# A change to a kernel

A Trainium2 kernel in raw Bass. Each change is traced through the code before it is run; then its result is given, and at the end why.

## The inputs

From the reference program:

~~~python
D_MODEL = 1024
BATCH = 1
SEQ = 1024
DEPTH = 1
DEC_BATCH = 8
DEC_SEQ = 8
PAST_LEN = 4096
PAGE_SIZE = 128
HEAD_DIM = 64
DILATED_GROUPS = ((128, 1), (512, 4), (2048, 16))
N_GROUPS = 3
H_A = 4
H_B = 4
D_A = N_GROUPS * H_A * HEAD_DIM
D_A_OUT = H_A * HEAD_DIM
D_B = H_B * HEAD_DIM
D_FF = 2816
CONV_W = 3
ROPE_THETA = 10000.0
EPS = 1e-6
Q_BLOCK = 128
SB_BIAS_INIT = -8.0
D_IN = 3 * D_A + 3 * D_B + 2 * D_MODEL
SPLITS = (D_A, 2 * D_A, 3 * D_A, 3 * D_A + D_B, 3 * D_A + 2 * D_B, 3 * D_A + 3 * D_B)
kernel_name = "hybrid_dilated_stickbreak_decoder_step"
_drawn_inputs = setup_inputs
def setup_inputs(seed: int = 0) -> dict:
    key = jax.random.key(seed)
    ks = jax.random.split(key, 24)
    f32 = jnp.float32
    def nrm(k, shape, scale):
        return jax.random.normal(k, shape, f32) * scale
    n_pages = PAST_LEN // PAGE_SIZE
    n_used = DEC_BATCH * n_pages
    n_pool = n_used + max(1, n_used // 4)
    perm = jax.random.permutation(ks[0], n_pool)
    page_table = perm[:n_used].reshape(DEC_BATCH, n_pages).astype(jnp.int32)
    win = [min(w, PAST_LEN) for (w, _) in DILATED_GROUPS]
    return {
        "x_prompt": nrm(ks[1], (BATCH, SEQ, D_MODEL), 1.0),
        "x_sample": nrm(ks[2], (DEC_BATCH, DEC_SEQ, D_MODEL), 1.0),
        "cache_kva1": nrm(ks[3], (DEPTH, DEC_BATCH, win[0], 2, H_A, HEAD_DIM), 1.0),
        "cache_kva2": nrm(ks[4], (DEPTH, DEC_BATCH, win[1], 2, H_A, HEAD_DIM), 1.0),
        "cache_kva3": nrm(ks[5], (DEPTH, DEC_BATCH, win[2], 2, H_A, HEAD_DIM), 1.0),
        "cache_kvb": nrm(ks[6], (DEPTH, n_pool, PAGE_SIZE, 2, H_B, HEAD_DIM), 1.0),
        "cache_conv": nrm(ks[7], (DEPTH, DEC_BATCH, CONV_W - 1, 2 * D_FF), 1.0),
        "page_table": page_table,
        "norm1_g": 1.0 + nrm(ks[8], (DEPTH, D_MODEL), 0.02),
        "w_in": nrm(ks[9], (DEPTH, D_MODEL, D_IN), D_MODEL ** -0.5),
        "b_gate": nrm(ks[10], (DEPTH, 2 * D_MODEL), 0.02),
        "w_proj_a": nrm(ks[11], (DEPTH, D_A_OUT, D_MODEL), D_A_OUT ** -0.5),
        "w_proj_b": nrm(ks[12], (DEPTH, D_B, D_MODEL), D_B ** -0.5),
        "w_o": nrm(ks[13], (DEPTH, D_MODEL, D_MODEL), D_MODEL ** -0.5),
        "norm2_g": 1.0 + nrm(ks[14], (DEPTH, D_MODEL), 0.02),
        "w_up": nrm(ks[15], (DEPTH, D_MODEL, 2 * D_FF), D_MODEL ** -0.5),
        "conv_w": nrm(ks[16], (DEPTH, CONV_W, 2 * D_FF), CONV_W ** -0.5),
        "conv_b": nrm(ks[17], (DEPTH, 2 * D_FF), 0.02),
        "w_down": nrm(ks[18], (DEPTH, D_FF, D_MODEL), D_FF ** -0.5),
        "sb_bias": SB_BIAS_INIT + nrm(ks[20], (DEPTH, H_B), 0.1),
        "norm_f_g": 1.0 + nrm(ks[19], (D_MODEL,), 0.02),
    }
def setup_inputs(seed=0):
    import zlib
    import numpy as np
    out = dict(_drawn_inputs(seed))
    spreads = {}
    factors = {'cache_kvb': 25.984,
     'norm1_g': 2.986,
     'b_gate': 8.0,
     'w_proj_b': 26.384,
     'norm2_g': 2.781,
     'conv_b': 3.682,
     'sb_bias': 64.0,
     'norm_f_g': 8.059}
    for name, (base, spread) in spreads.items():
        noise = np.random.default_rng([zlib.crc32(name.encode()), seed]).standard_normal(out[name].shape)
        drawn = base * np.exp(spread * noise) if base else spread * noise
        out[name] = __import__('jax').numpy.asarray(drawn.astype(out[name].dtype))
    for name, factor in factors.items():
        out[name] = (out[name] * factor).astype(out[name].dtype)
    return out
~~~

## The kernel

This version passes the check below. Parts that the changes do not touch are left out, as marked.

~~~python
from contextlib import ExitStack, contextmanager
import concourse.bass as bass
import numpy as np
from concourse import mybir
F32 = mybir.dt.float32
F32R = mybir.dt.float32r
I32 = mybir.dt.int32
ALU = mybir.AluOpType
ACT = mybir.ActivationFunctionType
AX = mybir.AxisListType
ds = bass.ds
P = 128
D = 1024
KD = D // P
SEQ = 1024
QT = SEQ // P
NB = 8
NS = 8
SROWS = NB * NS
ROWS = SEQ + SROWS
RT = QT + 1
HD = 64
PAST = 4096
PAGE = 128
PAGES = PAST // PAGE
NPOOL = 320
FF = 2816
FT = FF // P
# ... lines 29 to 32 left out
SCALE = HD ** -0.5
BIG = -1e30
# ... lines 35 to 40 left out
NKEY = NBLK * P + 3 * NS
def past_wait(eng, K):
    eng.sem_inc(K["passed"], 1)
# ... lines 44 to 51 left out
def shape_constants():
    pos = np.concatenate([np.arange(SEQ), np.tile(PAST + np.arange(NS), NB), np.zeros(P - SROWS)]).astype(np.float32)
    half = HD // 2
# ... lines 55 to 60 left out
    mask = np.full((P, 15, P), BIG, np.float32)
    for col, (g, kt) in enumerate(attention_keys(QT - 1)):
# ... lines 63 to 66 left out
    dec = np.full((P, NKEY), BIG, np.float32)
    for blk in range(NBLK):
# ... lines 69 to 72 left out
        ok = (delta >= 0) & (delta <= w) & (delta % dil == 0)
        dec[:, blk * P:(blk + 1) * P][ok] = 0.0
    for g, dil in enumerate(DILATIONS):
        delta = q[:, None] - np.arange(NS)[None, :]
        c0 = NBLK * P + NS * g
        dec[:, c0:c0 + NS][(delta >= 0) & (delta % dil == 0)] = 0.0
    later = (a[:, None] >= a[None, :]).astype(np.float32)
    strict = np.where(a[:, None] < a[None, :], 0.0, BIG).astype(np.float32)
    strict01 = (a[:, None] < a[None, :]).astype(np.float32)
    b, j = np.arange(SROWS)[:, None] // NS, np.arange(SROWS)[:, None] % NS
# ... lines 83 to 97 stand in the diff
        self.nc, self.ctx, self.stage, self.sems = nc, ctx, stage, []
    def sb(self, name, shape, dt=F32):
        return self.ctx.enter_context(self.nc.sbuf_tensor(f"{self.stage}_{name}", shape, dt))
    def psum(self, name, cols):
        return self.ctx.enter_context(self.nc.psum_tensor(f"{self.stage}_{name}", [P, cols], F32))
    def sem(self, name):
        self.sems.append(self.nc.alloc_semaphore(f"{self.stage}_{name}"))
        return self.sems[-1]
@contextmanager
def stage(nc, name):
# ... lines 108 to 112 left out
def rms_scale(act, dve, st, part):
# ... lines 114 to 119 left out
    dve.tensor_scalar(var[:, :], ss[:, :], 1.0 / D, EPS, ALU.mult, ALU.add).then_inc(st["var_ready"], 1)
# ... lines 121 to 123 left out
    dve.tensor_tensor(t1[:, :], r[:, :], r[:, :], ALU.mult).then_inc(step, 1)
    dve.wait_ge(step, 2)
    dve.tensor_tensor(t2[:, :], t1[:, :], var[:, :], ALU.mult).then_inc(step, 1)
    dve.wait_ge(step, 3)
    dve.tensor_scalar(t1[:, :], t2[:, :], -0.5, 1.5, ALU.mult, ALU.add).then_inc(step, 1)
    dve.wait_ge(step, 4)
    dve.tensor_tensor(st["rstd"][:, :], r[:, :], t1[:, :], ALU.mult).then_inc(step, 1)
    dve.wait_ge(step, 5)
def norm_buffers(s):
    st = {n: s.sb(n, [P, RT]) for n in ("ss", "var", "std", "r", "t1", "t2", "rstd")}
    st.update({n: s.sem(n) for n in ("ss_init", "ss_ready", "var_ready", "std_ready", "chain")})
    st["junk"] = s.sb("junk", [P, D])
    return st
def sum_squares(act, st, x, x_ready=None):
    act.wait_ge(st["ss_init"], 1)
    for t in range(RT):
        n = rows_of(t)
        if x_ready is not None:
            act.wait_ge(x_ready[t // 4], 16)
# ... lines 143 to 147 left out
def norm_transpose_stage(nc, K, name, x_dram, x, gain, hT_hi, hT_lo):
    with stage(nc, name) as s:
# ... lines 150 to 179 left out
        def _(dve):
# ... lines 181 to 184 left out
            def scale(t, u):
# ... lines 186 to 206 left out
        def _(pe):
            def turn(t, u):
                n = rows_of(t)
                pe.wait_ge(xn_ready, t + 1)
                for k in range(KD):
                    last = pe.transpose(tp[:, u * D + k * P:u * D + k * P + n], xn[0:n, u, k * P:(k + 1) * P],
                                        K["ident"][0:n, 0:n])
                last.then_inc(tp_ready, 1)
# ... lines 215 to 222 left out
def in_projection_stage(nc, K, a, hT_hi, hT_lo, zs, gs):
    with stage(nc, "inp") as s:
# ... lines 225 to 234 left out
        zbank = [ps[:, (7 - j) * 512:(8 - j) * 512] for j in range(3)]
        gbank = [ps[:, 0:1536], ps[:, 1536:3072]]
        raw_in, bg_in, hi_done, lo_done = (s.sem(n) for n in ("raw_in", "bg_in", "hi_done", "lo_done"))
        z_ready, rope_parts, rope_done, copy_done = (s.sem(n) for n in ("z_ready", "rope_parts", "rope_done", "copy_done"))
# ... lines 239 to 391 left out
        for part, c0 in enumerate((KA + 256 * g, VA + 256 * g)):
# ... lines 393 to 405 left out
        mask = s.sb("mask", [P, 15 * P])
# ... lines 407 to 409 left out
        oT = s.sb("oT", [P, 2, SEQ])
        sbank, tbank, obank = s.psum("sbank", 1024), s.psum("tbank", 1024), s.psum("obank", 1024)
        row_in = [s.sem(f"row_in{h}") for h in range(2)]
        mask_in, turned, s_ready, s_done, mx_done, nm_ready, exp_done = (s.sem(n) for n in (
            "mask_in", "turned", "s_ready", "s_done", "mx_done", "nm_ready", "exp_done"))
        read_out = [s.sem("act_read_out"), s.sem("dve_read_out")]
        o_ready, rden_ready, o_done, o_stored, copied = (s.sem(n) for n in ("o_ready", "rden_ready", "o_done", "o_stored", "copied"))
# ... lines 417 to 584 left out
            def values(n, w):
                hp, _, h = UNITS[n]
                e = t_at["p", n, w]
                pe.wait_ge(read_out[e % 2], e // 2 + 1)
                for j, (g, kt) in enumerate(keys[n][4 * w:4 * w + 4]):
                    last = pe.matmul(obank[:, n % 2 * 512:n % 2 * 512 + HD], pt[:, e % 2, j * P:j * P + P],
                                     vrow[:, hp, kt, g, h * HD:h * HD + HD], start=(w == 0 and j == 0),
                                     stop=(4 * w + j == len(keys[n]) - 1))
                if w == waves[n] - 1:
                    last.then_inc(o_ready, 1)
            def turn_out(p):
                out = bank(("o", p))
                pe.wait_ge(o_done, 2 * p + 2)
                pe.transpose(out[:, 0:P], on[:, p % 2, :], K["ident"][:, :]).then_inc(turned, 1)
# ... lines 599 to 617 left out
def prompt_stick_stage(nc, K, a, zs, oTd, extra_pool):
    with stage(nc, "ps") as s:
        qrow, krow, vrow = (s.sb(n, [P, QT, 256]) for n in ("qrow", "krow", "vrow"))
        qT, kT = s.sb("qT", [P, 2, SEQ]), s.sb("kT", [P, 2, SEQ])
        bias, strict, strict01 = s.sb("bias", [P, 4]), s.sb("strict", [P, P]), s.sb("strict01", [P, P])
        z, ex, sp_, aw = s.sb("z", [P, 3, 512]), s.sb("ex", [P, 2, 512]), s.sb("sp", [P, 2, 512]), s.sb("aw", [P, 2, 512])
        carry = s.sb("carry", [P, 2, 512])
        oT = s.sb("oT", [P, 2, SEQ])
        zbank, sbank, obank, tbank = (s.psum(n, 1024) for n in ("zbank", "sbank", "obank", "tbank"))
        rows_in, small_in, turned, moved = (s.sem(n) for n in ("rows_in", "small_in", "turned", "moved"))
        z_ready, z_done, abs_done, exp_done, ln_done, soft_done, sp_done = (s.sem(n) for n in (
            "z_ready", "z_done", "abs_done", "exp_done", "ln_done", "soft_done", "sp_done"))
        zeroed, carried, sum_ready, left, d_done, a_done, o_ready, o_done, o_stored = (s.sem(n) for n in (
            "zeroed", "carried", "sum_ready", "left", "d_done", "a_done", "o_ready", "o_done", "o_stored"))
        CHAINS = [(hp, h, qc) for hp in range(2) for h in range(2) for qc in range(2)]
        STEPS = [(c, kt) for c, (_, _, qc) in enumerate(CHAINS) for kt in range(4 * qc + 3, -1, -1)]
        M = len(STEPS)
        first = [m == 0 or STEPS[m - 1][0] != STEPS[m][0] for m in range(M)]
# ... lines 636 to 655 left out
            def soft(m):
                v, u, n = m % 3, m % 2, 512 - start[m]
                act.wait_ge(z_done, m + 1)
                if m >= 2:
                    act.wait_ge(soft_done, m - 1)
                act.activation(ex[:, u, 0:n], z[:, v, 0:n], ACT.Abs).then_inc(abs_done, 1)
                act.wait_ge(abs_done, m + 1)
                act.activation(ex[:, u, 0:n], ex[:, u, 0:n], ACT.Exp, scale=-1.0).then_inc(exp_done, 1)
                act.wait_ge(exp_done, m + 1)
                act.activation(ex[:, u, 0:n], ex[:, u, 0:n], ACT.Ln, bias=1.0).then_inc(ln_done, 1)
            def weights(m):
                n = 512 - start[m]
                act.wait_ge(d_done, m + 1)
                if m >= 2:
                    act.wait_ge(o_ready, m - 1)
                act.activation(aw[:, m % 2, 0:n], z[:, m % 3, 0:n], ACT.Exp).then_inc(a_done, 1)
# ... lines 672 to 689 left out
        def _(dve):
            dve.wait_ge(small_in, 48)
            def scores(m):
                v, n = m % 3, 512 - start[m]
                hp, h, _ = CHAINS[STEPS[m][0]]
                dve.wait_ge(z_ready, m + 1)
                if m >= 3:
                    dve.wait_ge(a_done, m - 2)
                hd = 2 * hp + h
                dve.tensor_scalar(z[:, v, 0:n], zbank[:, m % 2 * 512:m % 2 * 512 + n], SCALE, bias[:, hd:hd + 1],
                                  ALU.mult, ALU.add).then_inc(z_done, 1)
            def softplus(m):
                v, u, n = m % 3, m % 2, 512 - start[m]
                dve.wait_ge(ln_done, m + 1)
                if m >= 2:
                    dve.wait_ge(sum_ready, m - 1)
                    dve.wait_ge(carried, m - 1)
                dve.scalar_tensor_tensor(out=sp_[:, u, 0:n], in0=z[:, v, 0:n], scalar=0.0, in1=ex[:, u, 0:n],
                                         op0=ALU.max, op1=ALU.add).then_inc(soft_done, 1)
                dve.wait_ge(soft_done, m + 1)
                if diagonal[m]:
                    dve.tensor_tensor(sp_[:, u, 0:P], sp_[:, u, 0:P], strict01[:, :], ALU.mult).then_inc(sp_done, 1)
                    dve.wait_ge(sp_done, diagonals[m + 1])
# ... lines 713 to 726 left out
            def exponent(m):
                v, n = m % 3, 512 - start[m]
                dve.wait_ge(sum_ready, m + 1)
                dve.tensor_tensor(z[:, v, 0:n], z[:, v, 0:n], sbank[:, m % 2 * 512:m % 2 * 512 + n],
                                  ALU.subtract).then_inc(*((left, 1) if diagonal[m] else (d_done, 1)))
                if diagonal[m]:
                    dve.wait_ge(left, diagonals[m + 1])
                    dve.tensor_tensor(z[:, v, 0:P], z[:, v, 0:P], strict[:, :], ALU.add).then_inc(d_done, 1)
# ... lines 735 to 747 left out
        def _(pe):
# ... lines 749 to 757 left out
            def scores(m):
                c, kt = STEPS[m]
                hp, h, qc = CHAINS[c]
                part = slice(h * HD, h * HD + HD)
                if m >= 2:
                    pe.wait_ge(z_done, m - 1)
                pe.matmul(zbank[:, m % 2 * 512:m % 2 * 512 + 512 - start[m]], kT[part, hp, kt * P:kt * P + P],
                          qT[part, hp, qc * 512 + start[m]:qc * 512 + 512], start=True, stop=True).then_inc(z_ready, 1)
            def sums(m):
                n = 512 - start[m]
                out = sbank[:, m % 2 * 512:m % 2 * 512 + n]
                pe.wait_ge(soft_done, m + 1)
                if diagonal[m]:
                    pe.wait_ge(sp_done, diagonals[m + 1])
                if m >= 2:
                    pe.wait_ge(d_done, m - 1)
                if first[m]:
                    pe.matmul(out, K["later"][:, :], sp_[:, m % 2, 0:n], start=True, stop=True).then_inc(sum_ready, 1)
                    return
                pe.matmul(out, K["later"][:, :], sp_[:, m % 2, 0:n], start=True, stop=False)
                pe.wait_ge(carried, m)
                pe.matmul(out, K["ones"][:, :], carry[:, m % 2, start[m]:512], start=False, stop=True).then_inc(sum_ready, 1)
            def values(m):
                c, kt = STEPS[m]
                hp, h, _ = CHAINS[c]
                part = slice(h * HD, h * HD + HD)
                if first[m] and c >= 2:
                    pe.wait_ge(o_done, c - 1)
                pe.wait_ge(a_done, m + 1)
                col = (2 * hp + h) * HD
                pe.matmul(obank[part, c % 2 * 512 + start[m]:c % 2 * 512 + 512], vrow[:, kt, col:col + HD],
                          aw[:, m % 2, 0:512 - start[m]], start=first[m], stop=last_[m],
                          skip_group_check=True).then_inc(o_ready, 1)
# ... lines 791 to 799 left out
def sample_stage(nc, K, a, zs, keep):
    new = {
        "qpad": keep.sb("qpad", [P, 8, NB, 4 * NS]),
        "kT": keep.sb("kT", [P, 8, SROWS]),
        "sp": keep.sb("sp", [SROWS, NB, 4 * NS]),
        "aw": keep.sb("aw", [SROWS, NB, 4 * NS]),
        "v": keep.sb("v", [SROWS, 256]),
        "bias": keep.sb("bias", [P, 4 * NS]),
    }
    with stage(nc, "sa") as s:
        rows = s.sb("rows", [SROWS, ZC])
        bias4, own, own01 = s.sb("bias4", [P, 4]), s.sb("own", [SROWS, NB * 32]), s.sb("own01", [SROWS, NB * 32])
        z, ex = s.sb("z", [SROWS, NB * 32]), s.sb("ex", [SROWS, NB * 32])
        banks, zbank, sbank = s.psum("banks", 1024), s.psum("zbank", 512), s.psum("sbank", 512)
        rows_in, small_in, turned, zeroed, padded, kept, chain_a, chain_d, z_ready, sum_ready, bias_done = (
# ... lines 815 to 837 left out
        def _(dve):
            dve.memset(new["qpad"][:, :, :, :], 0.0).then_inc(zeroed, 1)
            dve.wait_ge(small_in, 48)
            dve.tensor_copy(new["bias"][:, :].rearrange("p (h i) -> p h i", i=NS),
                            bias4[:, :].unsqueeze(2).to_broadcast([P, 4, NS])).then_inc(bias_done, 1)
            dve.wait_ge(zeroed, 1)
            dve.wait_ge(turned, 2)
            for j in range(8):
                for h in range(2):
                    part, c = slice(h * HD, h * HD + HD), (2 * (j % 2) + h) * NS
                    dve.tensor_copy(new["qpad"][part, j, :, c:c + NS],
                                    banks[part, j * SROWS:(j + 1) * SROWS].rearrange("p (b i) -> p b i", i=NS)).then_inc(padded, 1)
            dve.tensor_copy(new["kT"][:, :, :].rearrange("p j c -> p (j c)"), banks[:, 512:1024]).then_inc(padded, 1)
            dve.tensor_copy(new["v"][:, :], rows[:, VB:VB + 256]).then_inc(kept, 1)
            dve.wait_ge(z_ready, 1)
            dve.wait_ge(bias_done, 1)
            dve.scalar_tensor_tensor(out=z[:, :].rearrange("p (b c) -> p b c", b=NB),
                                     in0=zbank[0:SROWS, 0:wide].rearrange("p (b c) -> p b c", b=NB), scalar=SCALE,
                                     in1=new["bias"][0:SROWS, :].unsqueeze(1).to_broadcast([SROWS, NB, 32]),
                                     op0=ALU.mult, op1=ALU.add).then_inc(chain_d, 1)
            dve.wait_ge(chain_a, 3)
            dve.scalar_tensor_tensor(out=ex[:, :], in0=z[:, :], scalar=0.0, in1=ex[:, :],
                                     op0=ALU.max, op1=ALU.add).then_inc(chain_d, 1)
            dve.wait_ge(chain_d, 2)
            dve.tensor_tensor(new["sp"][:, :, :].rearrange("p b c -> p (b c)"), ex[:, :], own01[:, :], ALU.mult).then_inc(chain_d, 1)
            dve.wait_ge(sum_ready, 1)
            dve.tensor_tensor(z[:, :], z[:, :], sbank[0:SROWS, 0:wide], ALU.subtract).then_inc(chain_d, 1)
            dve.wait_ge(chain_d, 4)
            dve.tensor_tensor(z[:, :], z[:, :], own[:, :], ALU.add).then_inc(chain_d, 1)
        @block.tensor
        def _(pe):
            pe.wait_ge(rows_in, 16)
            for which in range(2):
                for j in range(8):
                    c = col[which][j]
                    last = pe.transpose(banks[:, which * 512 + j * SROWS:which * 512 + (j + 1) * SROWS],
                                        rows[:, c:c + P], K["ident"][0:SROWS, 0:SROWS])
                last.then_inc(turned, 1)
            pe.wait_ge(padded, 17)
            for hp in range(2):
                last = pe.matmul(zbank[0:SROWS, 0:wide], new["kT"][:, 6 + hp, :],
                                 new["qpad"][:, 6 + hp, :, :].rearrange("p b c -> p (b c)"), start=(hp == 0), stop=(hp == 1))
            last.then_inc(z_ready, 1)
            pe.wait_ge(chain_d, 3)
            pe.matmul(sbank[0:SROWS, 0:wide], K["later"][0:SROWS, 0:SROWS],
                      new["sp"][:, :, :].rearrange("p b c -> p (b c)"), start=True, stop=True).then_inc(sum_ready, 1)
    return new
# ... lines 885 to 1127 stand in the diff
        kv = s.sb("kv", [P, 4, NBLK, 512])
        vnew = s.sb("vnew", [3 * NS, NB, 256])
        mask = s.sb("mask", [P, NKEY])
        kt = s.sb("kt", [P, 2, 4, P])
        sc, pr, pt = s.sb("sc", [P, NKEY]), s.sb("pr", [P, NKEY]), s.sb("pt", [P, 14, P])
        mx, nm, den, rden = (s.sb(n, [P, 1]) for n in ("mx", "nm", "den", "rden"))
        out = s.sb("out", [P, 256])
        oT = s.sb("oT", [P, 2, SROWS])
        sbank, tbank, obank, xbank = s.psum("sbank", 2048), s.psum("tbank", 1024), s.psum("obank", 512), s.psum("xbank", 512)
        kv_in = [s.sem(f"kv_in{i}") for i in range(4)]
        small_in, turned, s_ready, s_done, m_done, nm_ready, exp_done = (s.sem(n) for n in (
            "small_in", "turned", "s_ready", "s_done", "m_done", "nm_ready", "exp_done"))
        moved = [s.sem("act_moved"), s.sem("dve_moved")]
        o_ready, rden_ready, o_done, x_ready, x_done, o_stored = (s.sem(n) for n in (
# ... lines 1142 to 1146 left out
        def _(sp):
            sp.dma_start(mask[:, :], a["maskd"]).then_inc(small_in, 16)
            for g in range(3):
                sp.dma_start(vnew[g * NS:(g + 1) * NS, :, :],
                             zs[SEQ:ROWS, VA + g * 256:VA + g * 256 + 256].rearrange("(b i) c -> i b c", i=NS)).then_inc(small_in, 16)
            for b in range(NB):
                q = b % 4
                if b >= 4:
                    sp.wait_ge(o_ready, 1)
# ... lines 1156 to 1158 left out
            sp.wait_ge(x_done, 8)
            sp.dma_start(oTd[:, 0:2, SEQ:ROWS], oT[:, :, :]).then_inc(o_stored, 16)
            sp.wait_ge(o_stored, 16)
        def move(eng, r, f):
            u = f % 2
            eng.wait_ge(turned, r * RF + f + 1)
            wide = 512
            if f < 4 * KF:
                if f % KF == KF - 1:
                    wide = 256
                rows, dst = slice(0, P), kt[:, u, :, :].rearrange("p j c -> p (j c)")[:, 0:wide]
                src = tbank[:, u * 512:u * 512 + wide]
            else:
                j = 4 * (f - 4 * KF)
                n = min(4, 13 - j)
                rows, dst = slice(0, P), pt[:, j:j + n, :].rearrange("p j c -> p (j c)")
                src = tbank[:, u * 512:u * 512 + n * P]
# ... lines 1176 to 1190 left out
        def _(dve):
            dve.wait_ge(small_in, 64)
            for r in range(2):
# ... lines 1194 to 1212 left out
                for hp in range(2):
                    for h in range(2):
                        part, hd = slice(h * HD, h * HD + HD), 2 * hp + h
# ... lines 1216 to 1219 left out
        def _(pe):
            pairs = [(b, 2) for b in range(0, 12, 2)] + [(BLK1, 1)]
            def group(blk):
                return 1 if blk < BLK3 else 2 if blk < BLK1 else 0
            def bank(r, f):
# ... lines 1225 to 1238 left out
            def scores(r, q, i):
# ... lines 1240 to 1258 left out
            for r in range(2):
# ... lines 1260 to 1281 left out
                for q in range(4):
                    rows = slice(C * q, C * q + C)
                    for j in range(NBLK):
                        pe.matmul(obank[rows, 0:256], pt[:, j, rows], kv[:, q, j, 256:512], start=(j == 0), stop=False,
                                  tile_position=(0, C * q))
# ... lines 1287 to 1299 left out
        oT = s.sb("oT", [P, 4, ROWS])
        o_hi, o_lo = s.sb("o_hi", [P, 4, ROWS], F32R), s.sb("o_lo", [P, 4, ROWS], F32R)
        gate = s.sb("gate", [P, 2, ROWS])
        part = s.sb("part", [P, 2, ROWS])
# ... lines 1304 to 1413 left out
def ffn_stage(nc, K, a, o, h_hi, h_lo, x2, extra_pool):
    with stage(nc, "ff") as s:
# ... lines 1416 to 1419 left out
        before = s.sb("before", [P, 2 * FT, 2 * NB])
# ... lines 1421 to 1425 left out
        small_in, up_in, dn_in = s.sem("small_in"), s.sem("up_in"), s.sem("dn_in")
# ... lines 1427 to 1519 left out
        def _(dve):
# ... lines 1521 to 1556 left out
            def add(i):
# ... lines 1558 to 1648 left out
def program(nc, a, o, scratch):
    zs, gs, oTd = scratch["zs"], scratch["gs"], scratch["oTd"]
    with ExitStack() as ctx:
        s = Store(nc, ctx, "all")
        K = {}
# ... lines 1654 to 1656 left out
        k_in, K["passed"], copied = s.sem("k_in"), s.sem("passed"), s.sem("copied")
# ... lines 1658 to 1672 left out
        with ExitStack() as c1:
            new = sample_stage(nc, K, a, zs, Store(nc, c1, "new"))
# ... lines 1675 to 1689 left out
def kernel(**inputs):
    import concourse.bacc as bacc
    from concourse.bass_utils import run_bass_kernel_spmd as run
    def arr(name):
        return np.asarray(inputs[name])
    c = np.ascontiguousarray
    feeds = {
        "x": c(np.concatenate([arr("x_prompt").reshape(SEQ, D), arr("x_sample").reshape(SROWS, D)])),
        "norm1_g": arr("norm1_g").reshape(D), "w_in": arr("w_in").reshape(D, -1),
        "b_gate": c(arr("b_gate").reshape(2 * D // P, P).T),
        "w_proj_a": arr("w_proj_a").reshape(256, D), "w_proj_b": arr("w_proj_b").reshape(256, D),
# ... lines 1701 to 1707 stand in the diff
        "cache_conv": c(arr("cache_conv").reshape(NB * 2, 2 * FT, P).transpose(2, 1, 0)),
        **shape_constants(),
    }
    outs = {
        "y": (ROWS, D), "p1": (128, 512), "p2": (512, 512), "p3": (1024, 512), "pb": (SEQ, 512),
        "s1": (NB, 128, 512), "s2": (NB, 512, 512), "s3": (NB, 2048, 512), "sb": (SROWS, 512),
        "conv": (P, 2 * FT, 2 + 2 * NB),
    }
    nc = bacc.Bacc("TRN2", target_bir_lowering=False, num_devices=1)
# ... lines 1717 to 1737 left out
~~~

## The check

Each version is built for the chip and then run in the instruction-level simulator with its race detector on. The run must end, and the outputs must be finite and agree with the reference within bounds. A version can fail by a data race, a semaphore race, a deadlock, NaN or inf, wrong values, a read of memory that it has not written, or a refusal by the build. The simulator fills memory that was never written with NaN and refuses most reads of bytes that still belong to an earlier tile.

## Change 1, to the kernel above

~~~diff
--- before.py
+++ after.py
@@ -83,15 +83,17 @@
     col = np.arange(NB * 4 * NS)[None, :]
     own = np.zeros((P, NB * 4 * NS), np.float32)
     own[:SROWS] = (b == col // (4 * NS)) & (j < col % NS)
-    segment = np.ones((P, 4 * NS, PAGES), np.float32)
-    segment[:, :, 0] = 0.0
+    group, column = a // (4 * NS), a % (4 * NS)
+    same = column[:, None] == column[None, :]
+    after = (same & (group[:, None] > group[None, :])).astype(np.float32)
+    fold = (column[:, None] == np.arange(4 * NS)[None, :]).astype(np.float32)
     c = np.ascontiguousarray
     return {
         "ident": np.eye(P, dtype=np.float32), "later": later, "ones": np.ones((P, P), np.float32),
         "own01": own, "own": np.where(own > 0, 0.0, BIG).astype(np.float32),
         "strict": strict, "strict01": strict01,
         "cos": c(cos).reshape(P, RT * HD), "sin": c(sin).reshape(P, RT * HD),
-        "maskp": mask.reshape(P, 15 * P), "maskd": dec, "segment": segment.reshape(P, 4 * NS * PAGES),
+        "maskp": mask.reshape(P, 15 * P), "maskd": dec, "after": after, "every": same.astype(np.float32), "fold": fold,
     }
 class Store:
     def __init__(self, nc, ctx, stage):
@@ -885,243 +887,239 @@
 def sample_stick_stage(nc, K, a, zs, oTd, new):
     with stage(nc, "ss") as s:
         C = 4 * NS
-        W = C * PAGES
-        SLOTS = 2 * PAGES
-        pages = s.sb("pages", [P, SLOTS, 512])
+        HALF = PAGES // 2
+        STEPS = 2 * NB
+        SLOTS = 4
+        pages = s.sb("pages", [P, SLOTS * HALF, 512])
         table = s.sb("table", [1, NB * PAGES], I32)
-        segment = s.sb("segment", [P, W])
-        kt = s.sb("kt", [P, 2, 4, P])
-        z, ex = s.sb("z", [P, 2, W]), s.sb("ex", [P, W])
-        sp_ = s.sb("sp", [P, W + 1])
-        later_pages = s.sb("later_pages", [P, W])
-        aw, awn = s.sb("aw", [P, 2, PAGES, C]), s.sb("awn", [SROWS, 2, C])
-        out = s.sb("out", [C, 256])
+        bias, fold = s.sb("bias", [P, 1]), s.sb("fold", [P, C])
+        after, every = s.sb("after", [P, P]), s.sb("every", [P, P])
+        kt = s.sb("kt", [P, 2, 4, 512])
+        z, ex, sp_ = s.sb("z", [P, 2, 512]), s.sb("ex", [P, 2, 512]), s.sb("sp", [P, 2, 512])
+        suffix, aw = s.sb("suffix", [P, 2, 512]), s.sb("aw", [P, 2, 512])
+        awT = s.sb("awT", [P, 2, 4, P])
+        spread, total, nbias = s.sb("spread", [SROWS, NB, 4, C]), s.sb("total", [P, NB]), s.sb("nbias", [P, 2])
+        out = s.sb("out", [P, 256])
         oT = s.sb("oT", [P, 2, SROWS])
-        tbank, zbank, sbank, obank, xbank = s.psum("tbank", 1024), s.psum("zbank", 1024), s.psum("sbank", 1024), s.psum("obank", 512), s.psum("xbank", 512)
-        page_in = [[s.sem(f"page_in{u}{i}") for i in range(4)] for u in range(2)]
-        table_in, segment_in, turned, z_ready, z_done, ready0 = (s.sem(n) for n in ("table_in", "segment_in", "turned", "z_ready", "z_done", "ready0"))
-        moved = [s.sem("act_moved"), s.sem("dve_moved")]
-        abs_done, exp_done, ln_done, sp_done, scanned, sum_ready, d_done, a_done = (s.sem(n) for n in (
-            "abs_done", "exp_done", "ln_done", "sp_done", "scanned", "sum_ready", "d_done", "a_done"))
-        awn_done, o_ready, o_done, x_ready, x_done, o_stored = (s.sem(n) for n in ("awn_done", "o_ready", "o_done", "x_ready", "x_done", "o_stored"))
+        tbank, zbank, obank = s.psum("tbank", 1024), s.psum("zbank", 1024), s.psum("obank", 1024)
+        abank, xbank = s.psum("abank", 512), s.psum("xbank", 512)
+        page_in = [[s.sem(f"page_in{u}{g}") for g in range(4)] for u in range(SLOTS)]
+        table_in, small_in, spread_done, total_ready, total_done = (s.sem(n) for n in (
+            "table_in", "small_in", "spread_done", "total_ready", "total_done"))
+        turned, moved = s.sem("turned"), [s.sem("act_moved"), s.sem("dve_moved")]
+        z_ready, z_done, abs_done, exp_done, ln_done, sp_done, scanned, d_done = (s.sem(n) for n in (
+            "z_ready", "z_done", "abs_done", "exp_done", "ln_done", "sp_done", "scanned", "d_done"))
+        carry_ready, nbias_done, a_done, a_turned, a_moved, v_done = (s.sem(n) for n in (
+            "carry_ready", "nbias_done", "a_done", "a_turned", "a_moved", "v_done"))
+        o_done, x_ready, x_done, o_stored = (s.sem(n) for n in ("o_done", "x_ready", "x_done", "o_stored"))
         block = s.ctx.enter_context(nc.Block())
-        def load_pages(eng, first):
-            def load(b, u):
-                for i in range(first, 4, 2):
-                    with eng.Fori(0, 8) as j:
-                        page = eng.value_load(table[0:1, ds(b * PAGES + j + 8 * i, 1)], min_val=0, max_val=NPOOL - 1)
-                        eng.dma_start(pages[:, ds(j + (u * PAGES + 8 * i), 1), :],
-                                      a["pool"][ds(page, 1), :, :].rearrange("a p c -> p a c")).then_inc(page_in[u][i], 16)
-            load(0, 0)
-            load(1, 1)
-            with eng.Fori(1, NB // 2) as i:
-                for u in range(2):
-                    eng.wait_ge(o_ready, i * 2 + u - 1)
-                    past_wait(eng, K)
-                    load(i * 2 + u, u)
+        def load_pages(eng, groups):
+            for n in range(STEPS):
+                b, first = n // 2, HALF * (1 - n % 2)
+                u = n % SLOTS
+                if n >= SLOTS:
+                    eng.wait_ge(v_done, n - SLOTS + 1)
+                for g in groups:
+                    with eng.Fori(0, 4) as j:
+                        page = eng.value_load(table[0:1, ds(j + (b * PAGES + first + 4 * g), 1)], min_val=0, max_val=NPOOL - 1)
+                        eng.dma_start(pages[:, ds(j + (u * HALF + 4 * g), 1), :],
+                                      a["pool"][ds(page, 1), :, :].rearrange("a p c -> p a c")).then_inc(page_in[u][g], 16)
         @block.sync
         def _(sp):
             sp.dma_start(table[:, :], a["page_table"]).then_inc(table_in, 16)
-            sp.dma_start(segment[:, :], a["segment"]).then_inc(segment_in, 16)
+            sp.dma_start(bias[:, :], a["stick_bias"]).then_inc(small_in, 16)
+            sp.dma_start(fold[:, :], a["fold"]).then_inc(small_in, 16)
+            sp.dma_start(after[:, :], a["after"]).then_inc(small_in, 16)
+            sp.dma_start(every[:, :], a["every"]).then_inc(small_in, 16)
             sp.wait_ge(table_in, 16)
-            load_pages(sp, 0)
+            load_pages(sp, (0, 1))
             sp.wait_ge(x_done, 4 * NB)
             sp.dma_start(oTd[:, 2:4, SEQ:ROWS], oT[:, :, :]).then_inc(o_stored, 16)
             sp.wait_ge(o_stored, 16)
         @block.gpsimd
         def _(pool):
             pool.wait_ge(table_in, 16)
-            load_pages(pool, 1)
-        def move(eng, b, e):
+            load_pages(pool, (2, 3))
+        def move(eng, n, e):
             u = e % 2
-            eng.wait_ge(turned, b * 16 + e + 1)
-            src = tbank[:, u * 512:u * 512 + 512]
+            eng.wait_ge(turned, n * 8 + e + 1)
+            if n:
+                eng.wait_ge(z_ready, n)
+            dst, src = kt[:, u, e // 2, :], tbank[:, u * 512:u * 512 + 512]
             if u == 0:
-                eng.activation(kt[:, u, :, :].rearrange("p j c -> p (j c)"), src, ACT.Copy).then_inc(moved[0], 1)
+                eng.activation(dst, src, ACT.Copy).then_inc(moved[0], 1)
             else:
-                eng.tensor_copy(kt[:, u, :, :].rearrange("p j c -> p (j c)"), src).then_inc(moved[1], 1)
+                eng.tensor_copy(dst, src).then_inc(moved[1], 1)
         @block.scalar
         def _(act):
             act.preload_act_table_set(EXP_LN)
-            def soft(b, u):
-                act.wait_ge(z_done, b * 2 + 2)
-                if not isinstance(b, int) or b >= 1:
-                    act.wait_ge(sp_done, b)
-                act.activation(ex[:, :], z[:, u, :], ACT.Abs).then_inc(abs_done, 1)
-                act.wait_ge(abs_done, b + 1)
-                act.activation(ex[:, :], ex[:, :], ACT.Exp, scale=-1.0).then_inc(exp_done, 1)
-                act.wait_ge(exp_done, b + 1)
-                act.activation(ex[:, :], ex[:, :], ACT.Ln, bias=1.0).then_inc(ln_done, 1)
-            def weights(b, u):
-                act.wait_ge(d_done, b + 1)
-                if not isinstance(b, int) or b >= 2:
-                    act.wait_ge(o_ready, b - 1)
-                act.activation(aw[:, u, :, :].rearrange("p r c -> p c r"),
-                               z[:, u, :].rearrange("p (c r) -> p c r", c=C), ACT.Exp).then_inc(a_done, 1)
-            for e in range(0, 16, 2):
+            act.wait_ge(small_in, 64)
+            for e in range(0, 8, 2):
                 move(act, 0, e)
-            soft(0, 0)
-            def sequence(b, u):
-                for e in range(0, 8, 2):
-                    move(act, b + 1, e)
-                weights(b, u)
-                for e in range(8, 16, 2):
-                    move(act, b + 1, e)
-                soft(b + 1, 1 - u)
-            sequence(0, 0)
-            with act.Fori(0, NB // 2 - 1) as i:
-                sequence(i * 2 + 1, 1)
-                sequence(i * 2 + 2, 0)
-            weights(NB - 1, 1)
+            for n in range(STEPS):
+                u, more = n % 2, n + 1 < STEPS
+                if more:
+                    move(act, n + 1, 0)
+                act.wait_ge(z_ready, n + 1)
+                if n >= 2:
+                    act.wait_ge(sp_done, n - 1)
+                act.activation(ex[:, u, :], zbank[:, u * 512:u * 512 + 512], ACT.Abs, bias=bias[:, :], scale=SCALE).then_inc(abs_done, 1)
+                if more:
+                    move(act, n + 1, 2)
+                act.wait_ge(abs_done, n + 1)
+                act.activation(ex[:, u, :], ex[:, u, :], ACT.Exp, scale=-1.0).then_inc(exp_done, 1)
+                if more:
+                    move(act, n + 1, 4)
+                act.wait_ge(exp_done, n + 1)
+                act.activation(ex[:, u, :], ex[:, u, :], ACT.Ln, bias=1.0).then_inc(ln_done, 1)
+                if more:
+                    move(act, n + 1, 6)
+                act.wait_ge(d_done, n + 1)
+                act.wait_ge(nbias_done, n + 1)
+                if n >= 2:
+                    act.wait_ge(a_turned, n - 1)
+                act.activation(aw[:, u, :], z[:, u, :], ACT.Exp, bias=nbias[:, u:u + 1]).then_inc(a_done, 1)
         @block.vector
         def _(dve):
-            dve.memset(sp_[:, 0:1], 0.0).then_inc(ready0, 1)
-            dve.wait_ge(segment_in, 16)
-            dve.wait_ge(ready0, 1)
-            def scores(b, u, half):
-                dve.wait_ge(z_ready, b * 2 + half + 1)
-                if not isinstance(b, int) or b >= 2:
-                    dve.wait_ge(a_done, b - 1)
-                r = (1 - half) * (PAGES // 2)
-                dve.scalar_tensor_tensor(
-                    out=z[:, u, :].rearrange("p (c r) -> p c r", c=C)[:, :, r:r + PAGES // 2],
-                    in0=zbank[:, half * 512:half * 512 + 512].rearrange("p (r c) -> p c r", c=C), scalar=SCALE,
-                    in1=new["bias"][:, :].unsqueeze(2).to_broadcast([P, C, PAGES // 2]),
-                    op0=ALU.mult, op1=ALU.add).then_inc(z_done, 1)
-            def softplus(b, u):
-                dve.wait_ge(ln_done, b + 1)
-                if not isinstance(b, int) or b >= 1:
-                    dve.wait_ge(sum_ready, b)
-                dve.scalar_tensor_tensor(out=sp_[:, 1:W + 1], in0=z[:, u, :], scalar=0.0, in1=ex[:, :],
-                                         op0=ALU.max, op1=ALU.add).then_inc(sp_done, 1)
-                dve.wait_ge(sp_done, b + 1)
-                dve.tensor_tensor_scan(out=later_pages[:, :], data0=sp_[:, 0:W], data1=segment[:, :], initial=0.0,
-                                       op0=ALU.add, op1=ALU.mult).then_inc(scanned, 1)
-            def exponent(b, u):
-                dve.wait_ge(sum_ready, b + 1)
-                dve.tensor_tensor(z[:, u, :], z[:, u, :], sbank[:, :], ALU.subtract).then_inc(d_done, 1)
-            def keep_new(b, u):
-                if not isinstance(b, int) or b >= 2:
-                    dve.wait_ge(o_ready, b - 1)
-                dve.tensor_copy(awn[:, u, :], new["aw"][:, ds(b, 1), :].rearrange("p a c -> p (a c)")).then_inc(awn_done, 1)
+            dve.tensor_copy(spread[:, :, :, :], new["sp"][:, :, :].unsqueeze(2).to_broadcast([SROWS, NB, 4, C])).then_inc(spread_done, 1)
+            dve.wait_ge(small_in, 64)
+            dve.wait_ge(total_ready, 1)
+            dve.tensor_copy(total[:, :], xbank[:, 256:256 + NB]).then_inc(total_done, 1)
+            dve.wait_ge(total_done, 1)
+            for e in range(1, 8, 2):
+                move(dve, 0, e)
             def read_out(b):
-                dve.wait_ge(o_ready, b + 1)
-                if not isinstance(b, int) or b >= 1:
+                dve.wait_ge(v_done, 2 * b + 2)
+                if b:
                     dve.wait_ge(x_ready, b)
-                dve.tensor_copy(out[:, :], obank[0:C, 0:256]).then_inc(o_done, 1)
+                dve.tensor_copy(out[:, :], obank[:, b % 2 * 512:b % 2 * 512 + 256]).then_inc(o_done, 1)
             def place(b):
                 dve.wait_ge(x_ready, b + 1)
                 for hp in range(2):
                     for h in range(2):
                         part, c = slice(h * HD, h * HD + HD), hp * C + (2 * hp + h) * NS
-                        dve.tensor_copy(oT[part, hp, ds(b * NS, NS)], xbank[part, c:c + NS]).then_inc(x_done, 1)
-            for half in range(2):
-                for e in range(8 * half + 1, 8 * half + 8, 2):
-                    move(dve, 0, e)
-                scores(0, 0, half)
-            def sequence(b, u, place_last=True):
-                softplus(b, u)
-                for e in range(1, 8, 2):
-                    move(dve, b + 1, e)
-                scores(b + 1, 1 - u, 0)
-                keep_new(b, u)
-                exponent(b, u)
-                if place_last:
+                        dve.tensor_copy(oT[part, hp, b * NS:b * NS + NS], xbank[part, c:c + NS]).then_inc(x_done, 1)
+            for n in range(STEPS):
+                u, more = n % 2, n + 1 < STEPS
+                b = n // 2
+                dve.wait_ge(z_ready, n + 1)
+                if n >= 2:
+                    dve.wait_ge(a_done, n - 1)
+                dve.tensor_scalar(z[:, u, :], zbank[:, u * 512:u * 512 + 512], SCALE, bias[:, :], ALU.mult, ALU.add).then_inc(z_done, 1)
+                if more:
+                    move(dve, n + 1, 1)
+                    move(dve, n + 1, 3)
+                dve.wait_ge(ln_done, n + 1)
+                dve.wait_ge(z_done, n + 1)
+                dve.scalar_tensor_tensor(out=sp_[:, u, :], in0=z[:, u, :], scalar=0.0, in1=ex[:, u, :],
+                                         op0=ALU.max, op1=ALU.add).then_inc(sp_done, 1)
+                dve.wait_ge(sp_done, n + 1)
+                if n >= 2:
+                    dve.wait_ge(carry_ready, n)
+                dve.tensor_tensor_scan(out=suffix[:, u, ::-1], data0=sp_[:, u, ::-1],
+                                       data1=K["ones"][:, 0:1].to_broadcast([P, 512]), initial=0.0,
+                                       op0=ALU.add, op1=ALU.mult).then_inc(scanned, 1)
+                if more:
+                    move(dve, n + 1, 5)
+                dve.wait_ge(scanned, n + 1)
+                dve.tensor_tensor(z[:, u, :], z[:, u, :], suffix[:, u, :], ALU.subtract).then_inc(d_done, 1)
+                if more:
+                    move(dve, n + 1, 7)
+                dve.wait_ge(carry_ready, n + 1)
+                dve.scalar_tensor_tensor(out=nbias[:, u:u + 1], in0=xbank[:, 128:129], scalar=-1.0, in1=total[:, b:b + 1],
+                                         op0=ALU.mult, op1=ALU.subtract).then_inc(nbias_done, 1)
+                if n % 2 == 1 and b:
                     place(b - 1)
-                for e in range(9, 16, 2):
-                    move(dve, b + 1, e)
-                scores(b + 1, 1 - u, 1)
-                read_out(b)
-            sequence(0, 0, False)
-            with dve.Fori(0, NB // 2 - 1) as i:
-                sequence(i * 2 + 1, 1)
-                sequence(i * 2 + 2, 0)
-            b = NB - 1
-            softplus(b, 1)
-            keep_new(b, 1)
-            exponent(b, 1)
-            place(b - 1)
-            read_out(b)
-            place(b)
+                dve.wait_ge(a_turned, n + 1)
+                if n >= 2:
+                    dve.wait_ge(v_done, n - 1)
+                dve.tensor_copy(awT[:, u, :, :].rearrange("p j c -> p (j c)"), abank[:, :]).then_inc(a_moved, 1)
+                if n % 2 == 0 and b:
+                    read_out(b - 1)
+            read_out(NB - 1)
+            place(NB - 1)
         @block.tensor
         def _(pe):
-            def turn(b, u, e):
-                if e % 4 == 0:
-                    pe.wait_ge(page_in[u][e // 4], (b - u) * 64 + 128)
-                if e >= 2 or not isinstance(b, int) or b >= 1:
-                    pe.wait_ge(moved[e % 2], b * 8 + e // 2)
+            def turn(n):
+                for e in range(8):
+                    g, hp = e // 2, e % 2
+                    i = n * 8 + e
+                    if hp == 0:
+                        pe.wait_ge(page_in[n % SLOTS][g], 64 * (n // SLOTS + 1))
+                    if i >= 2:
+                        pe.wait_ge(moved[hp], i // 2)
+                    for j in range(4):
+                        last = pe.transpose(tbank[:, hp * 512 + j * P:hp * 512 + j * P + P],
+                                            pages[:, n % SLOTS * HALF + 4 * g + j, hp * P:hp * P + P], K["ident"][:, :])
+                    last.then_inc(turned, 1)
+            def scores(n):
+                for hp in range(2):
+                    pe.wait_ge(moved[hp], 4 * n + 4)
+                if n >= 2:
+                    pe.wait_ge(abs_done, n - 1)
+                    pe.wait_ge(z_done, n - 1)
+                for hp in range(2):
+                    for g in range(4):
+                        last = pe.matmul(zbank[C * g:C * g + C, n % 2 * 512:n % 2 * 512 + 512], new["qpad"][:, 6 + hp, n // 2, :],
+                                         kt[:, hp, g, :], start=(hp == 0), stop=(hp == 1), tile_position=(0, C * g))
+                last.then_inc(z_ready, 1)
+            def carry(n):
+                pe.wait_ge(scanned, n + 1)
+                if n:
+                    pe.wait_ge(nbias_done, n)
+                late = n % 2 == 0
+                last = pe.matmul(xbank[:, 128:129], after[:, :], suffix[:, n % 2, 0:1], start=True, stop=late)
+                if not late:
+                    last = pe.matmul(xbank[:, 128:129], every[:, :], suffix[:, (n - 1) % 2, 0:1], start=False, stop=True)
+                last.then_inc(carry_ready, 1)
+            def turn_weights(n):
+                pe.wait_ge(a_done, n + 1)
+                if n:
+                    pe.wait_ge(a_moved, n)
                 for j in range(4):
-                    page, hp = 2 * e + j // 2, j % 2
-                    last = pe.transpose(tbank[:, e % 2 * 512 + j * P:e % 2 * 512 + j * P + P],
-                                        pages[:, u * PAGES + page, hp * P:hp * P + P], K["ident"][:, :])
-                last.then_inc(turned, 1)
-            def scores(b, e):
-                pe.wait_ge(moved[e % 2], b * 8 + e // 2 + 1)
-                if e % 8 == 0 and (not isinstance(b, int) or b >= 1):
-                    pe.wait_ge(z_done, b * 2 + e // 8 - 1)
+                    last = pe.transpose(abank[:, j * P:j * P + P], aw[:, n % 2, j * P:j * P + P], K["ident"][:, :])
+                last.then_inc(a_turned, 1)
+            def values(n):
+                b, late = n // 2, n % 2 == 0
+                bank = obank[:, b % 2 * 512:b % 2 * 512 + 256]
+                if late and b >= 2:
+                    pe.wait_ge(o_done, b - 1)
+                if late:
+                    pe.matmul(bank[0:C, :], new["aw"][:, b, :], new["v"][:, :], start=True, stop=False)
+                pe.wait_ge(a_moved, n + 1)
                 for j in range(4):
-                    page, hp = 2 * e + j // 2, j % 2
-                    c = e // 8 * 512 + (PAGES - 1 - page) % (PAGES // 2) * C + hp * 2 * NS
-                    last = pe.matmul(zbank[:, c:c + 2 * NS], kt[:, e % 2, j, :],
-                                     new["qpad"][:, 6 + hp, ds(b, 1), hp * 2 * NS:hp * 2 * NS + 2 * NS].rearrange("p a c -> p (a c)"),
-                                     start=True, stop=True)
-                if e % 8 == 7:
-                    last.then_inc(z_ready, 1)
-            def pages_scores(b, u, half):
-                turn(b, u, 8 * half)
-                for e in range(8 * half + 1, 8 * half + 8):
-                    turn(b, u, e)
-                    scores(b, e - 1)
-                scores(b, 8 * half + 7)
-            def sums(b):
-                pe.wait_ge(scanned, b + 1)
-                if not isinstance(b, int) or b >= 1:
-                    pe.wait_ge(d_done, b)
-                for half in range(2):
-                    part = sbank[:, half * 512:half * 512 + 512]
-                    pe.matmul(part, K["later"][:, :], sp_[:, 1 + half * 512:513 + half * 512], start=True, stop=False)
-                    pe.matmul(part, K["ones"][:, :], later_pages[:, half * 512:half * 512 + 512], start=False, stop=False)
-                    last = pe.matmul(part, K["ones"][0:SROWS, :],
-                                     new["sp"][:, ds(b, 1), half * C // 2:half * C // 2 + C // 2].rearrange(
-                                         "p a c -> p (a c)").unsqueeze(2).to_broadcast([SROWS, C // 2, PAGES]),
-                                     start=False, stop=True)
-                last.then_inc(sum_ready, 1)
+                    for g in range(4):
+                        last = pe.matmul(bank[C * g:C * g + C, :], awT[:, n % 2, j, C * g:C * g + C],
+                                         pages[:, n % SLOTS * HALF + 4 * g + j, 256:512],
+                                         start=(late and j == 0 and g > 0), stop=(not late and j == 3), tile_position=(0, C * g))
+                last.then_inc(v_done, 1)
             def turn_out(b):
                 pe.wait_ge(o_done, b + 1)
-                if not isinstance(b, int) or b >= 1:
-                    pe.wait_ge(x_done, b * 4)
-                if not isinstance(b, int):
-                    past_wait(pe, K)
+                if b:
+                    pe.wait_ge(x_done, 4 * b)
                 for hp in range(2):
-                    last = pe.transpose(xbank[:, hp * C:hp * C + C], out[:, hp * P:hp * P + P], K["ident"][0:C, 0:C])
+                    last = pe.matmul(xbank[:, hp * C:hp * C + C], out[:, hp * P:hp * P + P], fold[:, :], start=True, stop=True)
                 last.then_inc(x_ready, 1)
-            def values(b, u):
-                pe.wait_ge(a_done, b + 1)
-                pe.wait_ge(awn_done, b + 1)
-                if not isinstance(b, int) or b >= 1:
-                    pe.wait_ge(o_done, b)
-                for page in range(PAGES):
-                    pe.matmul(obank[0:C, 0:256], aw[:, u, PAGES - 1 - page, :], pages[:, u * PAGES + page, 256:512],
-                              start=(page == 0), stop=False)
-                pe.matmul(obank[0:C, 0:256], awn[:, u, :], new["v"][:, :], start=False, stop=True).then_inc(o_ready, 1)
-            pages_scores(0, 0, 0)
-            pages_scores(0, 0, 1)
-            def sequence(b, u, out_last=True):
-                pages_scores(b + 1, 1 - u, 0)
-                sums(b)
-                if out_last:
-                    turn_out(b - 1)
-                pages_scores(b + 1, 1 - u, 1)
-                values(b, u)
-            sequence(0, 0, False)
-            with pe.Fori(0, NB // 2 - 1) as i:
-                sequence(i * 2 + 1, 1)
-                sequence(i * 2 + 2, 0)
-            b = NB - 1
-            sums(b)
-            turn_out(b - 1)
-            values(b, 1)
-            turn_out(b)
+            pe.wait_ge(spread_done, 1)
+            for b in range(NB):
+                last = pe.matmul(xbank[:, 256 + b:257 + b], spread[:, b, :, :].rearrange("p g c -> p (g c)"),
+                                 K["ones"][0:SROWS, 0:1], start=True, stop=True)
+            last.then_inc(total_ready, 1)
+            pe.wait_ge(total_done, 1)
+            turn(0)
+            pe.wait_ge(small_in, 64)
+            scores(0)
+            for n in range(STEPS):
+                if n + 1 < STEPS:
+                    turn(n + 1)
+                carry(n)
+                if n + 1 < STEPS:
+                    scores(n + 1)
+                turn_weights(n)
+                if n % 2 == 1 and n >= 3:
+                    turn_out(n // 2 - 1)
+                values(n)
+            turn_out(NB - 1)
 def sample_dilated_stage(nc, K, a, zs, oTd, new):
     with stage(nc, "sd") as s:
         C = 4 * NS
@@ -1701,7 +1699,8 @@
         "w_o": arr("w_o").reshape(D, D), "norm2_g": arr("norm2_g").reshape(D), "w_up": arr("w_up").reshape(D, 2 * FF),
         "conv_w": c(arr("conv_w").reshape(3, 2 * FT, P).transpose(2, 0, 1).reshape(P, 6 * FT)),
         "conv_b": c(arr("conv_b").reshape(2 * FT, P).T),
-        "w_down": arr("w_down").reshape(FF, D), "sb_bias": arr("sb_bias").reshape(4), "norm_f_g": arr("norm_f_g"),
+        "w_down": arr("w_down").reshape(FF, D), "sb_bias": arr("sb_bias").reshape(4),
+        "stick_bias": c(np.tile(np.repeat(arr("sb_bias").reshape(4), NS), 4).reshape(P, 1)), "norm_f_g": arr("norm_f_g"),
         "page_table": arr("page_table").reshape(1, NB * PAGES),
         "cache1": arr("cache_kva1").reshape(NB, 128, 512), "cache2": arr("cache_kva2").reshape(NB, 512, 512),
         "cache3": arr("cache_kva3").reshape(NB, 2048, 512), "pool": arr("cache_kvb").reshape(NPOOL, PAGE, 512),
~~~

### Trace

1. The diff, hunk by hunk.
 - Constants: `segment` is dropped; `after`, `every` ([P,P]) and `fold` ([P,32]) are added.
 - Buffers of `sample_stick_stage`: half-size steps (16 pages, 16 steps), four page slots, new `kt`, `suffix`, `awT`, `spread`, `total`, `nbias`; PSUM `tbank`, `zbank`, `obank` of two banks each, `abank` and `xbank` of one.
 - Loads: `page_in[u][g]`, reuse gated by `v_done`.
 - ACT, DVE and PE programs: rewritten and unrolled; `past_wait` calls go.
 - Feeds: `stick_bias` is added.

2. Space. PSUM is 2+2+2+1+1 = 8 banks, exactly full. In SBUF, `pages` stays 4·16·512·4 = 131072 bytes. The other new buffers are 1024 + 132 + 1024 + 16384 + 12288 + 8192 + 4096 + 4096 + 40 + 1024 + 512, giving 179884 for the stage. The `new` buffers add 13440 and the three visible constants 1536, giving 194860 of about 212,800. The unseen remainder of the "all" store cannot be totalled; about 18,000 bytes remain for it.

3. Loads. For n=0..3 there is no wait. n=4 waits `v_done` 1, so `values(0)` has finished, and `turn(0)` precedes it on PE, whose matmuls complete in program order. n=15 waits 12. Each group gets 4 DMAs of 16, so `64 * (n // SLOTS + 1)` is 64 at n=3, 128 at n=4 and 256 at n=15. The next round cannot add early because it needs `v_done`. Only full totals are waited for, as the DMA page of the Trainium skill asks. Constant waits replace the register ones that had `past_wait`; `sp.wait_ge(table_in, 16)` already preceded a `Fori` directly.

4. K transposes. `turn` uses bank hp and waits `moved[hp]` at i//2: i=2 waits 1, i=8 waits 4, i=127 waits 63. These equal the earlier moves of that parity. `move(n+1, e)` overwrites `kt` only after `z_ready` n+1, so `scores(n)` has read it. `scores(n)` waits 4n+4 on both engines. ACT reads bank 0 and DVE bank 1.

5. Does the order deadlock? Take n=3. PE runs `turn(4)`: e=2 needs ACT move 0, e=3 DVE move 1, e=4 ACT move 2 after Abs(3), e=5 DVE move 3. ACT reaches Ln after move 4, then move 6. DVE needs Ln, then scans (`carry_ready` 3 comes from `carry(2)`, already issued), does move 5, subtracts and does move 7. PE then does `carry(3)` and `scores(4)`; DVE gives `nbias_done` 4, ACT `a_done` 4, PE `turn_weights(3)` and `turn_out(0)` (`o_done` 1 came at n=2). Only then is `place(0)` satisfied, and `a_turned` 4 was raised before it. `values(3)` waits `a_moved` 4, which follows `place(0)`. No cycle appears. At n=15 the `if more` parts vanish; afterwards `read_out(7)` needs `v_done` 16 and `x_ready` 7, `turn_out(7)` needs `o_done` 8 and `x_done` 28, and `place(7)` brings `x_done` to 32.

6. Reuse of small buffers. `ex[u]` waits `sp_done` n-1. `z[u]` and `nbias[u]` are covered by `a_done` n-1, `aw[u]` by `a_turned` n-1, `awT[u]` by `v_done` n-1. `suffix[u]` at n=2 waits `carry_ready` 2, which covers `carry(1)` reading slot 0 through `every`. The subtract of n-2 is ordered through `d_done`, Exp and `a_done`.

7. `xbank` holds outputs, carry column 128 and totals. PE waits `total_done` before going on. `carry(n)` waits `nbias_done` n and `scanned` n+1, and that scan follows `place` on DVE's strict FIFO. Can `turn_out` write while `nbias(n)` reads? No: `turn_weights(n)` waited `a_done` n+1, which follows `nbias_done` n+1. The odd carry is two consecutive matmuls, so no other start clears its bits. `abank` alternates through `a_turned` and `a_moved`.

8. `obank` flags. For even n, `new["aw"]` starts quadrant 0; g=0 then accumulates, and g=1..3 start at j=0. The PSUM page of the Trainium skill puts the zero region at bank × quadrant, so these starts do not disturb each other. Odd n has no start and finds every bit set. `values(4)` waits `o_done` 1, so bank 0 has been read. `read_out(b-1)` reads the other bank from the one being written. `zbank` uses the same quadrant scheme.

9. `zbank` readers. After the same `z_ready` n+1, ACT runs `act.activation(ex[:, u, :], zbank[...], ACT.Abs...)` and DVE runs `dve.tensor_scalar(z[:, u, :], zbank[...]...)` on one bank. No wait orders them; `scores(n+2)` waits both. The bytes are only read, so the memory contents cannot race. The Trainium skill's PSUM page nevertheless reports that ScalarE-read with VectorE-read on one bank × quadrant collides on the chip. Whether the detector counts two reads is not shown. This stays open as the main exposure.

10. Values. Late pages come first: n even gives first=16. `suffix` is an inclusive reverse sum, matching `later`. `after[k,m]` adds later groups of the same column; `every` adds the whole late half to the early one. `spread` with ones gives the new-token sum for each (g,c). The exponent is z - suffix - carry - total, as before. `stick_bias` repeats h·8+i four times, matching the columns of `qpad`. Unused head columns of `qpad` are zero, so summing hp=0 and 1 is right. `fold` sums the four groups and `out` is written on all 128 partitions. Since z ≤ softplus(z) ≤ suffix, up to rounding, Exp cannot overflow.

11. Operands. The reversed scan has step -1 on both source and destination, with a step-0 `data1`. ALU roles match the old scan with the factor 1. Two SBUF inputs start at partition 0. `spread` is a [64,8,4,32] copy, three free dims. `nbias` has one PSUM tensor. N=1 matmuls stay in one bank. Whether the builder accepts `::-1` is not shown. `a["after"]` and the others are fed under those names; the declaration lines are left out.

12. Weighing. No unordered write, count error, cycle or wrong index was found. The riskiest new accesses are the paired `zbank` reads: their later overwrite is closed by `pe.wait_ge(abs_done, n - 1)` with `pe.wait_ge(z_done, n - 1)`, while the read-read overlap itself has no closing line and would be a bank conflict if counted. The reversed slice is a lesser risk. The forecast is a pass, with that reservation.

Verdict before the run: it passes the check (chance of passing: 66 in 100).

### Result

The version failed with a data race.

~~~text
PsumBankConflict: PSUM bank conflict (core 0): Activation READ(ss_zbank) and the earlier DVE READ(ss_zbank) both use PSUM bank 2, partitions 0-31, and nothing orders them: the earlier instruction is DVE instruction #825 and engine Activation is only synchronized with DVE instructions through #824.
Prior Instruction I-9321 : DVE TensorScalarPtr wait:S[ss_z_ready]>=1 out=[dt.float32@ss_z_set:[[1024, 128], [1, 512]]] in=[dt.float32@ss_zbank_set:[[1024, 128], [1, 512]], 0.125, dt.float32@ss_bias_set:[[1, 128], [1, 1]]] op0=AluOpType.mult reverse0=False op1=AluOpType.add reverse1=False apply_transpose=False is_tensor_scalar_addr=False is_scalar_tensor_tensor=False is_tensor_tensor_scan=False negate_second_output=False  update:S[ss_z_done]++1
Current Instruction I-8957 : ACT Activation wait:S[ss_z_ready]>=1 out=[dt.float32@ss_ex_set:[[1024, 128], [1, 512]]] in=[dt.float32@ss_zbank_set:[[1024, 128], [1, 512]], dt.float32@ss_bias_set:[[1, 128], [1, 1]], 0.125, 0] func=ActivationFunctionType.Abs  update:S[ss_abs_done]++1
~~~

## Trying a fix

Step 9 found this: ACT's `Abs` (I-8957) and DVE's `tensor_scalar` (I-9321) both read `ss_zbank`, bank 2, after `ss_z_ready` 1. ACT knows DVE only through #824, not #825. As long as both engines read this bank, a repair must order the reads; `z_done` already marks DVE's end.

~~~diff
--- before.py
+++ after.py
@@ -964,4 +964,5 @@
                 if n >= 2:
                     act.wait_ge(sp_done, n - 1)
+                act.wait_ge(z_done, n + 1)
                 act.activation(ex[:, u, :], zbank[:, u * 512:u * 512 + 512], ACT.Abs, bias=bias[:, :], scale=SCALE).then_inc(abs_done, 1)
                 if more:
~~~

`z_done` n+1 is raised by the completed DVE read of step n, so `Abs` follows it, and `scores(n + 2)` still waits for both. The new risk is a cycle: DVE reaches that read after `z_ready` n+1, `a_done` n-1 and its work of step n-1, none of which needs `Abs` of step n. `tbank` gives each reader its own bank. A fault in rounding, flags or a left-out line could still show, which keeps some doubt. Chance of passing: 85 in 100.

The patched version passed the check.

The pass confirms that, in the simulator, ordering `Abs` behind `z_done` n+1 removes the conflict and closes no cycle of waits; the patched version was not run on a chip. It cures the fault for both halves of `zbank` and keeps the direct read of `zbank`. It gives up the overlap of the two reads of a step, and it also holds `Abs` of step n behind the DVE instructions of step n-1, which stand before that read in DVE's queue. No other pair of this kind shows in the printed lines of the changed stage.

## Why change 1 failed

The run decides the point left open: two unordered reads of one bank count as a conflict. The PSUM page of the Trainium skill has the same rule, per bank × 32-partition quadrant, reads against reads included. Before the change, `soft` waited for `z_done` and read `z`, so DVE alone read `zbank`.

A chip would be exposed too: the page measured ScalarE-read with VectorE-read raising `PSUM_COLLISION` and mostly returning wrong data when the accesses overlap.

The trace in hindsight. Step 9 found the exact pair and went wrong in leaving it open instead of calling it a fault. It wrote "Whether the detector counts two reads is not shown", and step 12 forecast a pass "with that reservation". The check's text names a data race without saying whether two reads count, but the page cited in step 9 counts them. Two waits on the same `z_ready` value, on one bank and all quadrants, with nothing between the engines, were enough to forecast a failure by a data race.

Step 9 rightly noted that `scores(n+2)` waits for both readers, but that orders only the later write. Step 4 showed the safe pattern beside it: ACT reads bank 0 of `tbank`, DVE bank 1. The sums of step 2 recount correctly. The reversed slice of step 11 remains in the patched version, which passed, so it was accepted there.

To carry over. When a change makes a second engine read a PSUM tile directly, check that a semaphore orders the two readers within each bank and quadrant; a shared producer semaphore and a later writer that waits for both do not do it.
